# A change to a kernel

A Trainium2 kernel in Tile. Each change is traced through the code before it is run; then its result is given, and at the end why.

## The reference

~~~python
import jax, jax.numpy as jnp
from jax import lax
import numpy as np
D_MODEL = 1024
BATCH = 1
SEQ = 2048
DEPTH = 1
CHUNK = 64
Q_BLOCK = 128
NORM_EPS = 1e-6
MASK_VALUE = -1e30
TINY = 1e-30
MIX_WIDTH = D_MODEL
HGRN_HEADS = 4
HGRN_WIDTH = MIX_WIDTH // 4
HGRN_KEY_DIM = HGRN_WIDTH // HGRN_HEADS
HGRN_VAL_DIM = HGRN_WIDTH // HGRN_HEADS
POOL_WINDOWS = (2, 4, 8, 16)
POOL_GROUPS = len(POOL_WINDOWS)
POOL_WIDTH = MIX_WIDTH // 4
POOL_GROUP_DIM = POOL_WIDTH // POOL_GROUPS
FOX_HEADS = 8
FOX_WIDTH = MIX_WIDTH // 2
FOX_HEAD_DIM = FOX_WIDTH // FOX_HEADS
IN_WIDTHS = (HGRN_WIDTH, HGRN_WIDTH, HGRN_WIDTH, HGRN_WIDTH,
             POOL_WIDTH, POOL_WIDTH,
             FOX_WIDTH, FOX_WIDTH, FOX_WIDTH, FOX_WIDTH, FOX_HEADS)
IN_WIDTH = int(sum(IN_WIDTHS))
IN_SPLIT_POINTS = tuple(int(v) for v in np.cumsum(IN_WIDTHS)[:-1])
kernel_name = "hybrid_hgrn2_pool_fox_stream_encoder"
def _rmsnorm(x, g):
    xf = x.astype(jnp.float32)
    y = xf * lax.rsqrt(jnp.mean(xf * xf, axis=-1, keepdims=True) + NORM_EPS)
    return (y * g.astype(jnp.float32)).astype(x.dtype)
def _hgrn2_chunkwise(q, k, v, log_f):
    B, T, H, dk = q.shape
    dv = v.shape[-1]
    n = T // CHUNK
    def to_chunks(a):
        return a.astype(jnp.float32).reshape(B, n, CHUNK, H, a.shape[-1]).transpose(1, 0, 3, 2, 4)
    qc, kc, vc, gc = to_chunks(q), to_chunks(k), to_chunks(v), to_chunks(log_f)
    pos = jnp.arange(CHUNK)
    causal = (pos[:, None] >= pos[None, :])[:, :, None]
    causal_f = causal.astype(jnp.float32)
    def step(S, inp):
        qi, ki, vi, gi = inp
        b = jnp.cumsum(gi, axis=2)
        diff = b[:, :, :, None, :] - b[:, :, None, :, :]
        decay = jnp.exp(jnp.where(causal, diff, 0.0)) * causal_f
        attn = jnp.einsum('bhtd,bhsd,bhtsd->bhts', qi, ki, decay)
        o = (jnp.einsum('bhts,bhsv->bhtv', attn, vi)
             + jnp.einsum('bhtd,bhdv->bhtv', qi * jnp.exp(b), S))
        b_last = b[:, :, -1, :]
        S = (jnp.exp(b_last)[..., None] * S
             + jnp.einsum('bhsd,bhsv->bhdv', ki * jnp.exp(b_last[:, :, None, :] - b), vi))
        return S, o
    S0 = jnp.zeros((B, H, dk, dv), jnp.float32)
    _, o = lax.scan(step, S0, (qc, kc, vc, gc))
    return o.transpose(1, 0, 3, 2, 4).reshape(B, T, H, dv)
def _multiscale_pool(u):
    B, T, _ = u.shape
    uf = u.astype(jnp.float32).reshape(B, T, POOL_GROUPS, POOL_GROUP_DIM)
    cs = jnp.pad(jnp.cumsum(uf, axis=1), ((0, 0), (1, 0), (0, 0), (0, 0)))
    t = jnp.arange(T, dtype=jnp.float32)
    outs = []
    for g, w in enumerate(POOL_WINDOWS):
        c = cs[:, :, g]
        upper = c[:, 1:]
        lower = jnp.pad(c[:, :T + 1 - w], ((0, 0), (w - 1, 0), (0, 0)))
        count = jnp.minimum(t + 1.0, float(w))[None, :, None]
        outs.append((upper - lower) / count - uf[:, :, g])
    return jnp.stack(outs, axis=2)
def _forgetting_attention(q, k, v, log_f):
    B, T, H, D = q.shape
    c = jnp.cumsum(log_f, axis=1).transpose(0, 2, 1)
    scale = D ** -0.5
    outs = []
    for i in range(T // Q_BLOCK):
        q0, q1 = i * Q_BLOCK, (i + 1) * Q_BLOCK
        s = jnp.einsum('bqhd,bkhd->bhqk', q[:, q0:q1], k[:, :q1]).astype(jnp.float32) * scale
        mask = (q0 + jnp.arange(Q_BLOCK))[:, None] >= jnp.arange(q1)[None, :]
        bias = jnp.where(mask, c[:, :, q0:q1, None] - c[:, :, None, :q1], 0.0)
        p = jax.nn.softmax(jnp.where(mask, s + bias, MASK_VALUE), axis=-1)
        outs.append(jnp.einsum('bhqk,bkhd->bqhd', p.astype(v.dtype), v[:, :q1]))
    return jnp.concatenate(outs, axis=1)
def setup_inputs(seed: int = 0) -> dict:
    key = jax.random.key(seed)
    ks = jax.random.split(key, 11)
    f32 = jnp.float32
    x = jax.random.normal(ks[0], (BATCH, SEQ, D_MODEL), f32)
    lower_bounds = jax.random.normal(ks[1], (DEPTH, HGRN_WIDTH), f32)
    pre_norm_g = 1.0 + 0.05 * jax.random.normal(ks[2], (DEPTH, D_MODEL), f32)
    w_in = jax.random.normal(ks[3], (DEPTH, D_MODEL, IN_WIDTH), f32) * D_MODEL ** -0.5
    hgrn_norm_g = 1.0 + 0.05 * jax.random.normal(ks[4], (DEPTH, HGRN_WIDTH), f32)
    fox_f_bias = jax.random.uniform(ks[5], (DEPTH, FOX_HEADS), f32, minval=1.0, maxval=4.0)
    pool_w = jax.random.normal(ks[6], (DEPTH, POOL_GROUPS, POOL_GROUP_DIM, POOL_GROUP_DIM), f32) * POOL_GROUP_DIM ** -0.5
    pool_scale = jax.random.uniform(ks[7], (DEPTH, POOL_WIDTH), f32, minval=0.5, maxval=1.5)
    w_out = jax.random.normal(ks[8], (DEPTH, MIX_WIDTH, D_MODEL), f32) * MIX_WIDTH ** -0.5
    post_norm_g = 1.0 + 0.05 * jax.random.normal(ks[9], (DEPTH, D_MODEL), f32)
    return {"x": x, "lower_bounds": lower_bounds, "pre_norm_g": pre_norm_g, "w_in": w_in,
            "hgrn_norm_g": hgrn_norm_g, "fox_f_bias": fox_f_bias, "pool_w": pool_w,
            "pool_scale": pool_scale, "w_out": w_out, "post_norm_g": post_norm_g}
def reference(x, lower_bounds, pre_norm_g, w_in, hgrn_norm_g, fox_f_bias, pool_w, pool_scale, w_out, post_norm_g):
    B, T, _ = x.shape
    p = jax.nn.softmax(lower_bounds.astype(jnp.float32), axis=0)
    lbs = jnp.cumsum(p, axis=0) - p[0]
    for l in range(DEPTH):
        h = _rmsnorm(x, pre_norm_g[l])
        proj = jnp.einsum('btd,de->bte', h, w_in[l])
        q_a, f_a, i_a, g_a, u_b, g_b, q_c, k_c, v_c, g_c, f_c = jnp.split(proj, IN_SPLIT_POINTS, axis=-1)
        lb = lbs[l]
        z = f_a.astype(jnp.float32)
        f_gate = lb + (1.0 - lb) * jax.nn.sigmoid(z)
        log_f_a = jnp.log(jnp.maximum(f_gate, TINY))
        k_a = (1.0 - lb) * jax.nn.sigmoid(-z)
        hshape = (B, T, HGRN_HEADS, HGRN_KEY_DIM)
        o_a = _hgrn2_chunkwise(jax.nn.silu(q_a).reshape(hshape), k_a.reshape(hshape),
                               i_a.reshape(B, T, HGRN_HEADS, HGRN_VAL_DIM), log_f_a.reshape(hshape))
        o_a = _rmsnorm(o_a, hgrn_norm_g[l].reshape(HGRN_HEADS, HGRN_VAL_DIM)).reshape(B, T, HGRN_WIDTH)
        o_a = o_a.astype(x.dtype) * jax.nn.silu(g_a)
        pooled = _multiscale_pool(u_b)
        o_b = jnp.einsum('btgc,gcd->btgd', pooled, pool_w[l].astype(jnp.float32)).reshape(B, T, POOL_WIDTH)
        o_b = (o_b * pool_scale[l].astype(jnp.float32)).astype(x.dtype) * jax.nn.silu(g_b)
        log_f_c = jax.nn.log_sigmoid((f_c + fox_f_bias[l]).astype(jnp.float32))
        fshape = (B, T, FOX_HEADS, FOX_HEAD_DIM)
        o_c = _forgetting_attention(q_c.reshape(fshape), k_c.reshape(fshape), v_c.reshape(fshape), log_f_c)
        o_c = o_c.reshape(B, T, FOX_WIDTH).astype(x.dtype) * jax.nn.silu(g_c)
        mixed = jnp.concatenate([o_a, o_b, o_c], axis=-1)
        y = jnp.einsum('bte,ed->btd', mixed, w_out[l])
        x = x + _rmsnorm(y, post_norm_g[l])
    return x
_drawn_inputs = setup_inputs
def setup_inputs(seed=0):
    import zlib
    import numpy as np
    out = dict(_drawn_inputs(seed))
    spreads = {}
    factors = {}
    for name, (base, spread) in spreads.items():
        noise = np.random.default_rng([zlib.crc32(name.encode()), seed]).standard_normal(out[name].shape)
        drawn = base * np.exp(spread * noise) if base else spread * noise
        out[name] = __import__('jax').numpy.asarray(drawn.astype(out[name].dtype))
    for name, factor in factors.items():
        out[name] = (out[name] * factor).astype(out[name].dtype)
    return out
~~~

## The kernel

This version passes the check below. Parts that the changes do not touch are left out, as marked.

~~~python
import math
from contextlib import ExitStack
import concourse.bass as bass
import concourse.tile as tile
from concourse import mybir
from concourse.bass import ds, ts
from concourse.masks import make_identity
from concourse._compat import with_exitstack
F16 = mybir.dt.float16
BF16 = mybir.dt.bfloat16
F32 = mybir.dt.float32
I32 = mybir.dt.int32
I8 = mybir.dt.int8
AF = mybir.ActivationFunctionType
ALU = mybir.AluOpType
AX = mybir.AxisListType
PSUM = bass.MemoryType.PSUM
T = 2048
D = 1024
P = 128
NT = T // P
KC = D // P
GT = 512
NG = T // GT
EPS = 1e-6
TINY = 1e-30
SW = 256.0
SH = 16.0
INV = 1.0 / (SW * SH)
SM = 16.0
SV = 16.0
LEVELS = (64, 32, 16, 8, 4, 2)
WK = 2
NQ = 4
LEAD = 6
LAG = 3
GCPRE = 8
RATE = 0.67
POOL_LV = (64, 32, 16, 8, 4, 2)
LOGP = math.log(256.0)
NEG = -1e30
QA, FA, IA, GA, UB, GB, QC, KCOL, VC, GC, FC = (
    0, 256, 512, 768, 1024, 1280, 1536, 2048, 2560, 3072, 3584)
@with_exitstack
def kernel_body(
    ctx: ExitStack,
    tc: tile.TileContext,
    x, lower_bounds, pre_norm_g, w_in, hgrn_norm_g, fox_f_bias,
    pool_w, pool_scale, w_out, post_norm_g,
    out,
):
    nc = tc.nc
    V, S, G, PE = nc.vector, nc.scalar, nc.gpsimd, nc.tensor
    xf = x[0]
    outf = out[0]
    win = w_in[0]
    wout = w_out[0]
    cp = ctx.enter_context(tc.tile_pool(name="cp", bufs=1))
    spool = ctx.enter_context(tc.tile_pool(name="spool", bufs=3))
    S.preload_act_table_set("natural_log_exp_and_others")
    idf = cp.tile([P, P], F32, tag="idf", name="idf")
    make_identity(nc, idf)
    cneg = cp.tile([P, 8], F32, tag="cneg", name="cneg")
    G.memset(cneg, -0.5)
    g256 = cp.tile([P, KC], F32, tag="g256", name="g256")
    nc.scalar.dma_start(g256, pre_norm_g.rearrange("o (k p) -> p (o k)", p=P), allow_slow_non_contiguous=True)
    V.tensor_scalar(g256, g256, SW, None, op0=ALU.mult)
    fcs = cp.tile([P, NT, 8], F32, tag="fcs", name="fcs")
    chi = cp.tile([P, P], F16, tag="chi", name="chi")
    clo = cp.tile([P, P], F16, tag="clo", name="clo")
    biasg = cp.tile([P, NG, P], F32, tag="biasg", name="biasg")
    cref8 = cp.tile([P, NG, 8], F32, tag="cref8", name="cref8")
    qh_d = tc.dram_tile([4, P, T], F16, name="qh_d")
    ql_d = tc.dram_tile([4, P, T], F16, name="ql_d")
    kh_d = tc.dram_tile([4, P, T], F16, name="kh_d")
    kl_d = tc.dram_tile([4, P, T], F16, name="kl_d")
    na_d = tc.dram_tile([T, 256], F32, name="na_d")
    gc_d = tc.dram_tile([T, 512], F32, name="gc_d")
# ... lines 79 to 85 left out
    hpool = phA.enter_context(tc.tile_pool(name="hpool", bufs=1, reuse_waits="tile"))
    wpool = phA.enter_context(tc.tile_pool(name="wpool", bufs=3, reuse_waits="tile"))
    phP = ExitStack()
    psA = phP.enter_context(tc.tile_pool(name="psA", bufs=1, space=PSUM, reuse_waits="tile"))
    hTh = hpool.tile([P, KC, T], F16, tag="hTh", name="hTh")
    hTl = hpool.tile([P, KC, T], F16, tag="hTl", name="hTl")
    def pj(name):
        return psA.tile([P, 512], F32, tag="pj", name=name, bufs=2)
    def pm(name):
        return psA.tile([P, 512], F32, tag="pm", name=name, bufs=6)
    def load_w(segs, name, pool=None, hi_eng=None):
        n = sum(w for _, w in segs)
        pool = pool or wpool
        wh = pool.tile([P, KC, n], F16, tag="wh", name=f"wh_{name}")
        wl = pool.tile([P, KC, n], F16, tag="wl", name=f"wl_{name}")
        for q in range(KC // WK):
            st = wpool.tile([P, WK, n], F32, tag="wst", name=f"wst_{name}_{q}", bufs=3)
# ... lines 103 to 107 left out
            for kk in range(WK):
                k = q * WK + kk
                if hi_eng is None:
                    S.activation(wh[:, k, :], st[:, kk, :], AF.Copy, bias=0.0, scale=g256[:, k:k + 1])
                else:
                    hi_eng.tensor_scalar(wh[:, k, :], st[:, kk, :], g256[:, k:k + 1], 1.0, op0=ALU.mult, op1=ALU.mult)
                V.scalar_tensor_tensor(wl[:, k, :], st[:, kk, :], g256[:, k:k + 1], wh[:, k, :],
                                       op0=ALU.mult, op1=ALU.subtract)
        return wh, wl
    def proj_cm(ps, w, c0, g):
        wh, wl = w
        tok = ds(g * GT, GT)
        i = 0
        for a, b in ((wh, hTh), (wl, hTh), (wh, hTl)):
            for k in range(KC):
                PE.matmul(ps, a[:, k, c0:c0 + P], b[:, k, tok], start=i == 0, stop=i == 3 * KC - 1)
                i += 1
    def proj_tm(ps, w, c0, n, t):
        wh, wl = w
        tok = ds(t * P, P)
        i = 0
        for k in range(KC):
            for a, b in ((hTh, wh), (hTh, wl), (hTl, wh)):
                PE.matmul(ps, a[:, k, tok], b[:, k, c0:c0 + n], start=i == 0, stop=i == 3 * KC - 1)
                i += 1
    def x_load(xpool, t, tag="xt"):
        xt = (xpool if tag == "xt" else ap).tile([P, D], F32, tag=tag, name=f"xt{t}", bufs=1 if tag == "xt" else 2)
        nc.sync.dma_start(xt, xf[t * P:(t + 1) * P, :])
        ss = xpool.tile([P, 4], F32, tag="ss", name=f"ss{t}", bufs=2)
        xh = xpool.tile([P, D], F16, tag="xh", name=f"xh{t}", bufs=2)
        xl = xpool.tile([P, D], F16, tag="xl", name=f"xl{t}", bufs=2)
        S.activation(xh.bitcast(BF16), xt, AF.Square, bias=0.0, scale=1.0, accum_out=ss[:, 0:1])
        V.tensor_scalar(ss[:, 1:2], ss[:, 0:1], 1.0 / (D * SH * SH), EPS / (SH * SH),
                        op0=ALU.mult, op1=ALU.add)
        G.tensor_tensor(ss[:, 2:3], ss[:, 1:2], cneg[:, 0:1], op=ALU.pow)
        S.activation(xh, xt, AF.Copy, bias=0.0, scale=ss[:, 2:3])
        V.scalar_tensor_tensor(xl, xt, ss[:, 2:3], xh, op0=ALU.mult, op1=ALU.subtract)
        tok = ds(t * P, P)
# ... lines 146 to 148 left out
    ap = xs.enter_context(tc.tile_pool(name="apool", bufs=2, side="right", reuse_waits="tile"))
    def tok_i(t, wi, va):
        tt = t % 4
        pi = pj(f"pi{t}")
        proj_tm(pi[:, :264], wi, 0, 264, t)
        S.activation(va[:, tt, :], pi[:, :256], AF.Copy, bias=0.0, scale=INV)
        S.activation(fcs[:, t, :], pi[:, 256:264], AF.Copy, bias=0.0, scale=INV)
    def t512(tag, nm, bufs=2):
        return ap.tile([P, GT], F32, tag=tag, name=nm, bufs=bufs)
    def tmp(nm):
        return t512("tmp", nm, 4)
    def hgrn_f(g, ct, wf):
# ... lines 161 to 164 left out
        S.activation(E, pf, AF.Abs, bias=0.0, scale=INV)
        S.activation(z, pf, AF.Copy, bias=0.0, scale=INV)
        S.activation(E, E, AF.Exp, bias=0.0, scale=-1.0)
        S.activation(E, E, AF.Ln, bias=1.0, scale=1.0)
# ... lines 169 to 171 left out
        S.activation(z, z, AF.Exp, bias=0.0, scale=1.0)
        k = t512("k", f"k{u}")
        G.tensor_scalar(k, z, lbt[:, 4 + ct:5 + ct], 1.0, op0=ALU.mult, op1=ALU.mult)
        V.tensor_scalar(E, sg, -43.0, None, op0=ALU.max)
        S.activation(E, E, AF.Exp, bias=0.0, scale=-1.0)
        S.activation(E, E, AF.Ln, bias=lbt[:, 4 + ct:5 + ct], scale=lbt[:, 2 + ct:3 + ct])
        V.tensor_tensor(E, E, sg, op=ALU.add)
        V.tensor_scalar(E, E, lbt[:, 6 + ct:7 + ct], None, op0=ALU.max)
        b = t512("b", f"b{u}")
        V.tensor_tensor_scan(b, d0, E, initial=0.0, op0=ALU.mult, op1=ALU.add)
# ... lines 182 to 186 left out
        S.activation(k_d, lfo, AF.Exp, bias=0.0, scale=-1.0)
        S.activation(q_d, lfo, AF.Exp, bias=0.0, scale=1.0)
# ... lines 189 to 192 left out
        S.activation(kk, kk, AF.Exp, bias=0.0, scale=1.0)
        G.tensor_tensor(kk, kk, k, op=ALU.mult)
        e = t512("qhat", f"qhat{u}")
        S.activation(e, b, AF.Exp, bias=0.0, scale=1.0)
        el = ap.tile([P, 4], F32, tag="el", name=f"el{u}", bufs=2)
        V.tensor_copy(el, e.rearrange("p (n t) -> p n t", t=P)[:, :, P - 1])
        return dict(k=k, b=b, qd=q_d, kd=k_d, kk=kk, qh=e, el=el)
    def hgrn_q(g, ct, wq, f):
# ... lines 201 to 205 left out
        S.activation(th, th, AF.Exp, bias=0.0, scale=-1.0)
        V.tensor_scalar(th, th, 1.0, None, op0=ALU.add)
        V.reciprocal(th, th)
        qs = t512("qs", f"qs{u}")
# ... lines 210 to 213 left out
    def hgrn_unit(g, ct, feats, va):
# ... lines 215 to 217 left out
        at = ap.tile([P, 2, 4, P], F32, tag="at", name=f"at{u}", bufs=2)
        for hh in range(2):
            r = ds(64 * hh, 64)
            pd = pm(f"pd{u}_{hh}")
            for tt in range(4):
                tok = ds(tt * P, P)
                PE.matmul(pd[:, tok], f["kd"][r, tok], f["qd"][r, tok], start=tt == 0, stop=tt == 3, skip_group_check=True)
            V.tensor_tensor(at[:, hh], pd.rearrange("p (t s) -> p t s", t=4),
                            mdiag.unsqueeze(1).to_broadcast([P, 4, P]), op=ALU.mult)
        pk = pm(f"pk{u}")
        for tt in range(4):
            PE.transpose(pk[:, tt * P:(tt + 1) * P], f["kk"][:, tt * P:(tt + 1) * P], idf)
        khT = t512("khT", f"khT{u}", 1)
        S.activation(khT, pk, AF.Copy, bias=0.0, scale=1.0)
        yield "B"
        for li, h in enumerate(LEVELS):
            X = t512("X", f"X{u}_{h}", 4)
            Z = Zs[zc[0] % NZ]
# ... lines 236 to 239 left out
            mid = bv[:, :, 0, h - 1:h].to_broadcast([P, n, h])
            E1 = G if h in POOL_LV else V
            E1.tensor_tensor(Xv[:, :, 1, :], bv[:, :, 1, :], mid, op=ALU.subtract)
            E1.tensor_tensor(Xv[:, :, 0, :], mid, bv[:, :, 0, :], op=ALU.subtract)
# ... lines 244 to 253 left out
            for tt in range(4):
                PE.matmul(plv[:, tt].rearrange("p u c -> p (u c)"), X[:, tt * P:(tt + 1) * P], Z[:, tt].rearrange("p u c -> p (u c)"),
                          start=tt == 0, stop=tt == 3, skip_group_check=True)
            nb = 64 // h
            for hh in range(2):
# ... lines 259 to 261 left out
            if li == 1:
                pu = pm(f"pu{u}")
                for tt in range(4):
                    PE.matmul(pu[:, tt * P:(tt + 1) * P], khT[:, tt * P:(tt + 1) * P], va[:, tt, ct * P:(ct + 1) * P],
                              start=tt == 0, stop=tt == 3, skip_group_check=True)
                olds = []
                for tt in range(4):
# ... lines 269 to 276 left out
            if li == 3:
                po = pm(f"po{u}")
                for tt in range(4):
                    PE.matmul(po[:, tt * P:(tt + 1) * P], f["qh"][:, tt * P:(tt + 1) * P], olds[tt], start=tt == 0, stop=False,
                              skip_group_check=True)
            if li % 2 == 1:
                yield "L"
        for tt in range(4):
            for hh in range(2):
                c = 64 * hh
                PE.matmul(po[:, tt * P + c:tt * P + c + 64], at[:, hh, tt, :], va[:, tt, ct * P + c:ct * P + c + 64],
                          start=False, stop=(tt == 3 and hh == 1), skip_group_check=True)
        sq = tmp(f"sq{u}")
        S.activation(sq, po, AF.Square, bias=0.0, scale=1.0)
        rs = ap.tile([P, 16], F32, tag="rs", name=f"rs{u}", bufs=2)
# ... lines 292 to 297 left out
        nc.sync.dma_start(na_d[g * GT:(g + 1) * GT, ct * P:(ct + 1) * P].rearrange("(t p) c -> p t c", p=P),
                          ma.rearrange("p (t c) -> p t c", t=4))
        yield "D"
    def split(pool, src, scale, nm, n=GT):
        hi = pool.tile([P, GT], F16, tag="sph", name=f"{nm}h")[:, :n]
        lo = pool.tile([P, GT], F16, tag="spl", name=f"{nm}l")[:, :n]
        S.activation(hi, src, AF.Copy, bias=0.0, scale=scale)
        if scale == 1.0:
            V.tensor_tensor(lo, src, hi, op=ALU.subtract)
        else:
            V.scalar_tensor_tensor(lo, src, scale, hi, op0=ALU.mult, op1=ALU.subtract)
        return hi, lo
    def store_cm(src, ct, g):
        for v, dst in zip(split(spool, src, 1.0, f"mb{ct}_{g}_"), (bh_d, bl_d)):
            nc.sync.dma_start(dst[4 * g:4 * g + 4, :, ct, :].rearrange("t p c -> p t c"),
                              v.rearrange("p (t c) -> p t c", t=4))
    def store_tm(src, slot, g):
        for v, dst in zip(split(spool, src, 1.0, f"mx{slot}_{g}_"), (mh_d, ml_d)):
            nc.sync.dma_start(dst[g * GT:(g + 1) * GT, slot * P:(slot + 1) * P].rearrange("(t p) c -> p t c", p=P),
                              v.rearrange("p (t c) -> p t c", t=4))
    def kq_chunk(nm, half, c, g, w, hd, ld):
        ps = pj(f"p{nm}{half}{c}{g}")
        proj_cm(ps, w, c * P, g)
        hi, lo = split(spool, ps, INV, f"{nm}{half}{c}{g}")
        ct = 2 * half + c
        nc.sync.dma_start(hd[ct, :, g * GT:(g + 1) * GT], hi)
        nc.sync.dma_start(ld[ct, :, g * GT:(g + 1) * GT], lo)
    def kq_blocks():
        todo = [("k", KCOL, 1, kh_d, kl_d), ("q", QC, 0, qh_d, ql_d), ("q", QC, 1, qh_d, ql_d)]
        ws = [load_w([(todo[0][1] + 256, 256)], "k1")]
        yield
        for n, (nm, base, half, hd, ld) in enumerate(todo):
            if n + 1 < len(todo):
                nx = todo[n + 1]
                ws.append(load_w([(nx[1] + 256 * nx[2], 256)], f"{nx[0]}{nx[2]}"))
            else:
                ws.append(load_w([(GA, 256)], "ga"))
            for c in range(2):
                for g in range(NG):
                    kq_chunk(nm, half, c, g, ws[n], hd, ld)
                    yield
        state["wga"] = ws[-1]
    xstk = ExitStack()
    gwp = xstk.enter_context(tc.tile_pool(name="gwp", bufs=1, side="right", reuse_waits="tile"))
    xpool = xstk.enter_context(tc.tile_pool(name="xpool", bufs=2, side="right", reuse_waits="tile"))
    units = [(g, ct) for g in range(NG) for ct in range(2)]
    def new_tokens(g):
        return ap.tile([P, 4, 256], F32, tag="va", name=f"va{g}", bufs=2)
# ... lines 346 to 356 left out
    lbt = ap.tile([P, 8], F32, tag="lbt", name="lbt", bufs=1)
    nc.sync.dma_start(lbt[:, 0:2], lower_bounds.rearrange("o (c p) -> p (o c)", p=P), allow_slow_non_contiguous=True)
    lb_e = ap.tile([P, 2], F32, tag="lb_e", name="lb_e", bufs=1)
    V.tensor_tensor(lb_e, lbt[:, 0:2], lbt[:, 0:2], op=ALU.subtract)
    S.activation(lb_e, lb_e, AF.Exp, bias=0.0, scale=1.0)
    lb_r = ap.tile([P, 2], F32, tag="lb_r", name="lb_r", bufs=1)
# ... lines 363 to 365 left out
    V.tensor_scalar(lbt[:, 4:6], lbt[:, 2:4], -1.0, 1.0, op0=ALU.mult, op1=ALU.add)
    V.tensor_scalar(lb_e, lbt[:, 2:4], 2.0 ** -50, None, op0=ALU.max)
    V.tensor_scalar(lb_r, lbt[:, 2:4], TINY, 2.0 ** -50, op0=ALU.max, op1=ALU.min)
    S.activation(lb_e, lb_e, AF.Ln, bias=0.0, scale=1.0)
    S.activation(lb_r, lb_r, AF.Ln, bias=0.0, scale=2.0 ** 50)
    V.tensor_tensor(lbt[:, 6:8], lb_e, lb_r, op=ALU.add)
    d0 = ap.tile([P, GT], F32, tag="d0", name="d0", bufs=1)
    G.memset(d0, 1.0)
    G.memset(d0.rearrange("p (n t) -> p n t", t=P)[:, :, 0:1], 0.0)
    odd = ap.tile([P, 2], F32, tag="odd", name="odd", bufs=1)
# ... lines 376 to 378 left out
    for h in LEVELS:
        m = ap.tile([P, 64], I8, tag=f"m{h}", name=f"m{h}", bufs=1)
# ... lines 381 to 387 left out
    mdiag = ap.tile([P, P], F32, tag="mdiag", name="mdiag", bufs=1)
# ... lines 389 to 395 left out
    idh = cp.tile([P, P], F16, tag="idh", name="idh")
    V.tensor_copy(idh, idf)
    idb = cp.tile([P, P], BF16, tag="idb", name="idb")
    V.tensor_copy(idb, idf)
    negq = cp.tile([P, P], BF16, tag="negq", name="negq")
# ... lines 401 to 403 left out
    negk = cp.tile([P, P], BF16, tag="negk", name="negk")
# ... lines 405 to 407 left out
    NS = 5
    Sst, Scur = [], [0, 0]
    for ct in range(2):
        Sst.append([])
        for i in range(NS):
            s0 = ap.tile([P, P], F32, tag=f"S{ct}_{i}", name=f"S{ct}_{i}", bufs=1)
            V.memset(s0, 0.0)
            Sst[ct].append(s0)
    NZ = 3
    Zs = []
    for i in range(NZ):
        z = ap.tile([P, 4, 2, 64], F32, tag=f"Z{i}", name=f"Z{i}", bufs=1)
# ... lines 420 to 427 left out
    x_load(xpool, 7)
    prev = None
    kq = None
    for n, (g, ct) in enumerate(units):
        nxt = units[n + 1] if n + 1 < len(units) else None
        def fill(j):
            if ct == 0 and g + 1 < NG:
# ... lines 435 to 440 left out
            elif ct == 1:
                if j % 2 == 0:
                    kq_chunk("k", 0, j // 2, g, wk0, kh_d, kl_d)
                elif g + 2 < NG:
                    x_load(xpool, 4 * (g + 2) + 2 + j // 2)
            else:
                next(kq)
        gen = hgrn_unit(g, ct, feats, toks[g])
        if n == 5:
            kq = kq_blocks()
            next(kq)
        if nxt:
            feats[nxt] = hgrn_f(nxt[0], nxt[1], wf)
        else:
            next(kq)
        if prev:
            next(prev)
        if nxt:
            hgrn_q(nxt[0], nxt[1], wq, feats[nxt])
        else:
            next(kq)
        next(gen)
        fill(0)
        fill(1)
        next(gen)
        fill(2)
        next(gen)
        fill(3)
        next(gen)
        prev = gen
    next(kq)
    next(kq)
    next(prev)
    xstk.close()
    xs.close()
    vp = ctx.enter_context(tc.tile_pool(name="vp", bufs=1, side="right", reuse_waits="tile"))
    Vt = vp.tile([P, NT, 8, 130], F16, tag="Vt", name="Vt")
    G.memset(Vt[:, :, :, 64:65], SV)
    K2, KA = [None] * NG, [None] * NG
    for c in range(2):
        K2[c] = vp.tile([P, 8, GT], F16, tag=f"K2_{c}", name=f"K2_{c}")
        KA[c] = vp.tile([P, 8, GT], F16, tag=f"KA_{c}", name=f"KA_{c}")
    QMs, QQs, QBs = [], [], []
    for i in range(NQ):
        qm = vp.tile([P, GT], F16, tag=f"QM{i}", name=f"QM{i}")
        G.memset(qm[64:68], 256.0)
        G.memset(qm[64:66], 0.0)
        qb = vp.tile([P, GT], F16, tag=f"QB{i}", name=f"QB{i}")
        G.memset(qb[64:68], 0.0)
        QMs.append(qm)
        QBs.append(qb)
        QQs.append(vp.tile([P, GT], F16, tag=f"QQ{i}", name=f"QQ{i}"))
    bs = ExitStack()
    fp = bs.enter_context(tc.tile_pool(name="fpool", bufs=1, side="right", reuse_waits="tile"))
    def fgates():
        fb = fp.tile([P, 8], F32, tag="fb", name="fb")
        nc.sync.dma_start(fb, fox_f_bias[0:1, :].to_broadcast([P, 8]))
        iot = fp.tile([P, P], I32, tag="iot", name="iot")
        G.iota(iot, pattern=[[1, P]], base=P, channel_multiplier=-1)
        V.tensor_scalar(iot, iot, 7, None, op0=ALU.bitwise_and)
        dlt = fp.tile([P, P], F32, tag="dlt", name="dlt")
        V.tensor_scalar(dlt, iot, 0, None, op0=ALU.is_equal)
        A0 = fp.tile([P, P], F32, tag="A0", name="A0")
        G.affine_select(out=A0, in_=dlt, pattern=[[1, P]], compare_op=ALU.is_ge, fill=0.0, base=-8, channel_multiplier=-1)
        V.tensor_tensor(fcs, fcs, fb.unsqueeze(1).to_broadcast([P, NT, 8]), op=ALU.add)
        fz = fcs.rearrange("p n h -> p (n h)")
        ea = fp.tile([P, P], F32, tag="ea", name="ea")
        S.activation(ea, fz, AF.Abs, bias=0.0, scale=1.0)
        S.activation(ea, ea, AF.Exp, bias=0.0, scale=-1.0)
        S.activation(ea, ea, AF.Ln, bias=1.0, scale=1.0)
        V.scalar_tensor_tensor(ea, fz, 0.0, ea, op0=ALU.min, op1=ALU.subtract)
        Bs, Ls = [], []
        for g in range(NG):
            Bg = fp.tile([P, P], F32, tag=f"B{g}", name=f"B{g}")
            G.affine_select(out=Bg, in_=dlt, pattern=[[0, P]], compare_op=ALU.is_ge, fill=0.0,
                            base=32 * g - 1, channel_multiplier=-1)
            Lg = fp.tile([P, P], F32, tag=f"L{g}", name=f"L{g}")
# ... lines 518 to 520 left out
        ones = fp.tile([P, P], F32, tag="ones", name="ones")
        G.memset(ones, 1.0)
        yield
        p1 = pm("fT")
        PE.transpose(p1[:, :P], ea, idf)
        lfT = fp.tile([P, P], F32, tag="lfT", name="lfT")
        V.tensor_copy(lfT, p1[:, :P])
        cw = fp.tile([P, P], F32, tag="cw", name="cw")
        V.tensor_tensor_scan(cw, ones, lfT, initial=0.0, op0=ALU.mult, op1=ALU.add)
        totb = fp.tile([P, P], F32, tag="totb", name="totb")
        V.tensor_scalar(totb, ones, cw[:, P - 1:P], None, op0=ALU.mult)
        yield
        pdl = pm("dl")
        pcr = pm("cr")
        for g in range(NG):
            PE.matmul(pdl[:, g:g + 1], Ls[g], totb[:, 0:1], start=g == 0, stop=g == NG - 1, skip_group_check=True)
            PE.matmul(pcr[:, 8 * g:8 * g + 8], totb, Bs[g][:, 0:8], start=g == 0, stop=g == NG - 1, skip_group_check=True)
        dl = fp.tile([P, NG], F32, tag="dl", name="dl")
        V.tensor_copy(dl, pdl[:, :NG])
        V.tensor_scalar(cref8.rearrange("p g h -> p (g h)"), pcr[:, :32], 8.0, None, op0=ALU.mult)
        crs = []
        for g in range(NG):
            cr = fp.tile([P, P], F32, tag=f"crel{g}", name=f"crel{g}")
            V.tensor_scalar(cr, cw, dl[:, g:g + 1], None, op0=ALU.add)
            crs.append(cr)
        c32 = fp.tile([P, P], F32, tag="c32", name="c32")
        V.tensor_scalar(c32, crs[0], -1.0 / 32, None, op0=ALU.mult)
        V.tensor_copy(chi, c32)
        V.tensor_tensor(clo, c32, chi, op=ALU.subtract)
        for i, src in enumerate((chi, clo)):
            nc.sync.dma_start(c_d[i].rearrange("h (t c) -> t h c", c=P), src)
        yield
        pb = pm("pbias")
        for g in range(NG):
            PE.transpose(pb[:, g * P:(g + 1) * P], crs[g], idf)
        V.tensor_scalar(biasg.rearrange("p g c -> p (g c)"), pb, -1.0, LOGP, op0=ALU.mult, op1=ALU.add)
        yield
    fg = fgates()
    i = 0
    for _ in kq:
        if i % 3 == 0:
            next(fg, None)
        i += 1
    for _ in fg:
        pass
    bs.close()
    bp = bs.enter_context(tc.tile_pool(name="bpool", bufs=2, side="right", reuse_waits="tile"))
    pscl = bp.tile([P, 2], F32, tag="pscl", name="pscl", bufs=1)
    nc.sync.dma_start(pscl, pool_scale.rearrange("o (c p) -> p (o c)", p=P), allow_slow_non_contiguous=True)
    V.tensor_scalar(pscl, pscl, SM * INV * 0.5, None, op0=ALU.mult)
    def kload(c):
        G.memset(KA[c][64:68], 256.0)
        tok = ds(c * GT, GT)
        nc.sync.dma_start(KA[c][66:68], c_d[:, :, tok])
        nc.sync.dma_start(KA[c][0:64], kh_d[:, :, tok].rearrange("c (e p) t -> p (c e) t", p=64))
        nc.sync.dma_start(K2[c][0:64], kh_d[:, :, tok].rearrange("c (e p) t -> p (c e) t", p=64))
        nc.sync.dma_start(K2[c][64:128], kl_d[:, :, tok].rearrange("c (e p) t -> p (c e) t", p=64))
    def v_block(half):
        w = load_w([(VC + 256 * half, 256)], f"v{half}") if half else wv0
        for t in range(NT):
            ps = pj(f"pv{half}_{t}")
            proj_tm(ps[:, :256], w, 0, 256, t)
            pv = ps[:, :256].rearrange("p (h d) -> p h d", d=64)
            vh = Vt[:, t, 4 * half:4 * half + 4, 0:64]
            S.activation(vh, pv, AF.Copy, bias=0.0, scale=INV * SV)
            V.scalar_tensor_tensor(Vt[:, t, 4 * half:4 * half + 4, 65:129], pv, INV * SV, vh, op0=ALU.mult, op1=ALU.subtract)
            yield
    def pool_block(wu, wgb):
        later = None
        for ct in range(2):
            pw = bp.tile([P, P], F32, tag="pw", name=f"pw{ct}", bufs=2)
            V.memset(pw, 0.0)
            for q in range(2):
                nc.sync.dma_start(pw[64 * q:64 * q + 64, 64 * q:64 * q + 64], pool_w[0, 2 * ct + q])
            wins = (2, 4) if ct == 0 else (8, 16)
            cor = bp.tile([P, 16], F32, tag="cor", name=f"cor{ct}", bufs=2)
            G.iota(cor, pattern=[[1, 16]], base=1, channel_multiplier=0, allow_small_or_imprecise_dtypes=True)
            invw = bp.tile([P, 1], F32, tag="invw", name=f"invw{ct}", bufs=2)
            for q in range(2):
# ... lines 600 to 602 left out
            V.reciprocal(cor, cor)
            carry = None
            for g in range(NG):
                pu = pj(f"pu{ct}{g}")
                proj_cm(pu, wu, ct * P, g)
                ut = bp.tile([P, 16 + GT], F32, tag="ut", name=f"ut{ct}{g}", bufs=2)
                if g == 0:
                    V.memset(ut[:, 0:16], 0.0)
                else:
                    V.tensor_copy(ut[:, 0:16], carry[:, GT:GT + 16])
                S.activation(ut[:, 16:], pu, AF.Copy, bias=0.0, scale=INV)
                carry = ut
                cur, n = ut, 16 + GT
                accs = {}
                wd = 1
                while wd < wins[1]:
                    nx = bp.tile([P, 16 + GT], F32, tag=f"acc{wd.bit_length() % 2}", name=f"acc{ct}{g}_{wd}", bufs=1)
# ... lines 620 to 624 left out
                po = bp.tile([P, GT], F32, tag="po", name=f"po{ct}{g}", bufs=2)
# ... lines 626 to 633 left out
                gt = bp.tile([P, GT], F32, tag="gtb", name=f"gtb{ct}{g}", bufs=2)
# ... lines 635 to 638 left out
                def later(ct=ct, g=g, po=po, gt=gt, pw=pw):
                    pp = pm(f"pp{ct}{g}")
                    PE.matmul(pp, pw, po, start=True, stop=True)
                    mb = bp.tile([P, GT], F32, tag="mb", name=f"mb{ct}{g}", bufs=1)
                    V.scalar_tensor_tensor(mb, pp, pscl[:, ct:ct + 1], gt, op0=ALU.mult, op1=ALU.mult)
                    store_cm(mb, ct, g)
                yield
        yield
        later()
    wv0 = load_w([(VC, 256)], "v0")
    gnb = bp.tile([P, 256], F32, tag="gnb", name="gnb", bufs=1)
    nc.sync.dma_start(gnb, hgrn_norm_g[0:1, :].to_broadcast([P, 256]))
    V.tensor_scalar(gnb, gnb, SM * INV * 0.5, None, op0=ALU.mult)
    for t in range(NT):
        rows = slice(t * P, (t + 1) * P)
        na = bp.tile([P, 256], F32, tag="na", name=f"na{t}", bufs=2)
# ... lines 655 to 657 left out
        ga = bp.tile([P, 256], F32, tag="ga", name=f"ga{t}", bufs=1)
# ... lines 659 to 665 left out
        for _ in v_block(half):
# ... lines 667 to 671 left out
    for _ in pool_block(wu, wgb):
# ... lines 673 to 676 left out
    wk = ctx.enter_context(tc.tile_pool(name="wk", bufs=2, side="right", reuse_waits="tile"))
    psB = ctx.enter_context(tc.tile_pool(name="psB", bufs=1, space=PSUM, reuse_waits="tile"))
    def bank(tag, name, bufs=2):
        return psB.tile([P, 512], F32, tag=tag, name=name, bufs=bufs)
    def gc_steps():
        for t in range(NT):
            for half in range(2):
                ps = bank("ty", f"pgc{half}_{t}")
                proj_tm(ps[:, :256], wgc[half], 0, 256, t)
                gt = spool.tile([P, 256], F32, tag="gtc", name=f"gtc{half}_{t}", bufs=2)
                S.activation(gt, ps[:, :256], AF.Tanh, bias=0.0, scale=INV * 0.5)
                V.scalar_tensor_tensor(gt, gt, 1.0, ps[:, :256], op0=ALU.add, op1=ALU.mult)
                nc.sync.dma_start(gc_d[t * P:(t + 1) * P, 256 * half:256 * half + 256], gt)
                yield
    lz = {}
    def open_late():
        phA.close()
        kp = ctx.enter_context(tc.tile_pool(name="kp", bufs=1, reuse_waits="tile"))
        for c in range(2, NG):
            K2[c] = kp.tile([P, 8, GT], F16, tag=f"K2_{c}", name=f"K2_{c}")
            KA[c] = kp.tile([P, 8, GT], F16, tag=f"KA_{c}", name=f"KA_{c}")
        lz["kp"] = kp
        lz["woh"] = kp.tile([P, KC, D], F16, tag="woh", name="woh")
        lz["wol"] = kp.tile([P, KC, D], F16, tag="wol", name="wol")
        lz["gpo"] = kp.tile([P, D], F32, tag="gpo", name="gpo")
    def late_loads():
        kp, woh, wol = lz["kp"], lz["woh"], lz["wol"]
        kload(2)
        for k in range(KC):
            st = kp.tile([P, D], F32, tag="xr", name=f"wo{k}", bufs=2)
            kr = (0, 1, 4, 5, 6, 7, 2, 3)[k]
            nc.sync.dma_start(st, wout[kr * P:(kr + 1) * P, :])
            S.activation(woh[:, k, :], st, AF.Copy, bias=0.0, scale=SW)
            V.scalar_tensor_tensor(wol[:, k, :], st, SW, woh[:, k, :], op0=ALU.mult, op1=ALU.subtract)
            yield
        nc.sync.dma_start(lz["gpo"], post_norm_g[0:1, :].to_broadcast([P, D]))
        kload(3)
        yield
    order = [(g, h) for g in range(NG) for h in range(8)]
    def max_steps():
        for n, (g, h) in enumerate(order):
            i = n % NQ
            r = slice(64 * (h % 2), 64 * (h % 2) + 64)
            tok = ds(g * GT, GT)
            nc.sync.dma_start(QMs[i][0:64], qh_d[h // 2, r, tok])
            nc.sync.dma_start(QQs[i][0:64], qh_d[h // 2, r, tok])
            nc.sync.dma_start(QQs[i][64:128], qh_d[h // 2, r, tok])
            nc.sync.dma_start(QBs[i][0:64], ql_d[h // 2, r, tok])
            M = wk.tile([P, 4, 4], F32, tag="M", name=f"M{g}_{h}", bufs=2) if g else None
            Mf = wk.tile([P, 4], F32, tag="Mf", name=f"Mf{g}_{h}", bufs=2)
            for qi in range(4):
                for c in range(g + 1):
                    last = c == g
                    w = (qi + 1) * P if last else GT
                    mx = bank("mx", f"mx{g}_{h}_{qi}_{c}")
                    PE.matmul(mx[:, :w], QMs[i][:68, qi * P:(qi + 1) * P], KA[c][:68, h, :w], start=True, stop=not last)
                    if last:
                        PE.matmul(mx[:, w - P:w], idb, negq, start=False, stop=True)
                    dst = M[:, qi, c:c + 1] if g else Mf[:, qi:qi + 1]
                    V.tensor_reduce(dst, mx[:, :w], op=ALU.max, axis=AX.X)
                    yield n
            if g > 0:
                V.tensor_reduce(Mf, M[:, :, :g + 1], op=ALU.max, axis=AX.X)
            V.tensor_scalar(Mf, Mf, cref8[:, g, h:h + 1], -1.0 / 256, op0=ALU.add, op1=ALU.mult)
            Mc = wk.tile([P, 4, 2], F16, tag="Mc", name=f"Mc{g}_{h}", bufs=2)
            V.tensor_copy(Mc[:, :, 0], Mf)
            V.tensor_tensor(Mc[:, :, 1], Mf, Mc[:, :, 0], op=ALU.subtract)
            yield n
            pt = bank("ty", f"mt{g}_{h}")
            for qi in range(4):
                PE.matmul(pt[64:66, qi * P:(qi + 1) * P], Mc[:, qi, :], idh, start=qi == 0, stop=qi == 3, skip_group_check=True)
            S.activation(QBs[i][64:66], pt[64:66], AF.Copy, bias=0.0, scale=1.0)
            yield n + 1
    def scores(n, g, h, j):
        i = n % NQ
        q0 = max(0, j - 4 * g)
        off = q0 * P
        diag = j >= 4 * g
        c, jj = j // 4, j % 4
        st = bank("st", f"st{g}_{h}_{j}")
        PE.matmul(st[:, off:], K2[c][:, h, jj * P:(jj + 1) * P], QQs[i][:, off:], start=True, stop=False)
        PE.matmul(st[:, off:], KA[c][:68, h, jj * P:(jj + 1) * P], QBs[i][:68, off:], start=False, stop=not diag)
        if diag:
            PE.matmul(st[:, off:off + P], idb, negk, start=False, stop=True)
        pf = wk.tile([P, GT], F32, tag="pf", name=f"pf{g}_{h}_{j}", bufs=3)
        ph = wk.tile([P, GT], F16, tag="ph", name=f"ph{g}_{h}_{j}", bufs=5)
        pl = wk.tile([P, GT], F16, tag="pl", name=f"pl{g}_{h}_{j}", bufs=4)
        bias = biasg[:, g, 8 * j + h:8 * j + h + 1]
        k = state["step"] % 4
        state["step"] += 1
        S.activation(pf[:, off:], st[:, off:], AF.Exp, bias=bias, scale=0.125)
        if k % 2 == 0:
            G.tensor_scalar(ph[:, off:], pf[:, off:], 1.0, 1.0, op0=ALU.mult, op1=ALU.mult)
        else:
            S.activation(ph[:, off:], st[:, off:], AF.Exp, bias=bias, scale=0.125)
        (G if k == 1 else V).tensor_tensor(pl[:, off:], pf[:, off:], ph[:, off:], op=ALU.subtract)
        return ph, pl, q0
    def values(n, g, h, j, ph, pl, q0):
        if j == 0:
            state[n] = bank("o", f"o{g}_{h}")
        po = state[n]
        pov = po[:, :260].rearrange("p (q d) -> p q d", d=65)
        for qi in range(q0, 4):
            qs = slice(qi * P, (qi + 1) * P)
            PE.matmul(pov[:, qi, :], ph[:, qs], Vt[:, j, h, 0:65], start=(j == 0 and qi == 0), stop=False, skip_group_check=True)
            PE.matmul(pov[:, qi, 0:64], ph[:, qs], Vt[:, j, h, 65:129], start=False, stop=False, skip_group_check=True)
            PE.matmul(pov[:, qi, :], pl[:, qs], Vt[:, j, h, 0:65], start=False, stop=(j == 4 * g + qi), skip_group_check=True)
        if j < 4 * g + 3:
            return
        if h % 2 == 0:
            state["oc"] = wk.tile([P, 4, P], F32, tag="oc", name=f"oc{g}_{h}", bufs=2)
            state["gt"] = wk.tile([P, 4, P], F32, tag="gt", name=f"gtl{g}_{h}", bufs=1)
            nc.sync.dma_start(state["gt"], gc_d[g * GT:(g + 1) * GT, (h // 2) * P:(h // 2 + 1) * P].rearrange("(q p) c -> p q c", p=P))
        oc, gt = state["oc"], state["gt"]
        rl = wk.tile([P, 4], F32, tag="rl", name=f"rl{g}_{h}", bufs=2)
        V.reciprocal(rl, pov[:, :, 64])
        V.tensor_scalar(rl, rl, SM * INV * 0.5, None, op0=ALU.mult)
        cs = slice(64 * (h % 2), 64 * (h % 2) + 64)
        V.tensor_tensor(oc[:, :, cs], pov[:, :, 0:64], rl.unsqueeze(2).to_broadcast([P, 4, 64]), op=ALU.mult)
# ... lines 796 to 799 left out
    def out_tile(t, tags):
        kp, woh, wol, gpo = lz["kp"], lz["woh"], lz["wol"], lz["gpo"]
        mh = kp.tile([P, KC, P], F16, tag="mh", name=f"mh{t}", bufs=2)
        ml = kp.tile([P, KC, P], F16, tag="ml", name=f"ml{t}", bufs=2)
# ... lines 804 to 806 left out
        ss = kp.tile([P, 4], F32, tag="oss", name=f"oss{t}", bufs=2)
        xr = kp.tile([P, D], F32, tag="xr", name=f"xr{t}", bufs=2)
        nc.sync.dma_start(xr, xf[t * P:(t + 1) * P, :])
        yt = kp.tile([P, D], F32, tag="yt", name=f"yt{t}", bufs=2)
        yield
        for q in range(2):
            py = bank(tags[q], f"y{t}_{q}")
            i = 0
            cs = slice(512 * q, 512 * q + 512)
            for k in range(KC):
                for a, b in ((mh, woh), (mh, wol), (ml, woh)):
                    PE.matmul(py, a[:, k, :], b[:, k, cs], start=i == 0, stop=i == 3 * KC - 1)
                    i += 1
                if k < KC - 1:
                    yield
            junk = kp.tile([P, GT], BF16, tag="junk", name=f"ojunk{t}_{q}", bufs=1)
            S.activation(junk, py, AF.Square, bias=0.0, scale=1.0, accum_out=ss[:, q:q + 1])
            V.tensor_tensor(yt[:, cs], py, gpo[:, cs], op=ALU.mult)
            yield
        V.tensor_tensor(ss[:, 2:3], ss[:, 0:1], ss[:, 1:2], op=ALU.add)
        V.tensor_scalar(ss[:, 2:3], ss[:, 2:3], 1.0 / D, EPS * (SM * SW) ** 2, op0=ALU.mult, op1=ALU.add)
        G.tensor_tensor(ss[:, 3:4], ss[:, 2:3], cneg[:, 0:1], op=ALU.pow)
        V.scalar_tensor_tensor(yt, yt, ss[:, 3:4], xr, op0=ALU.mult, op1=ALU.add)
        nc.sync.dma_start(outf[t * P:(t + 1) * P, :], yt)
    def out_steps():
        for t in range(NT):
            tail = t >= NT - 4
            tags = (("ty", "ty"), ("st", "st"), ("mx", "mx"), ("o", "o"))[t % 4] if tail else ("ty", "ty")
            while t // 4 >= state["done"]:
                yield False
            for _ in out_tile(t, tags):
                yield True
    state["done"] = 0
    maxs = max_steps()
    outs = out_steps()
    loads = iter(())
    gcs = gc_steps()
    pend = []
    durs = [4 * g + 4 for g, h in order]
    starts = [sum(durs[:n]) for n in range(len(order))]
    deadlines = []
    for n in range(len(order)):
        d0_ = durs[max(n - 1, 0)]
        y = durs[n] + 2
        for k in range(y):
            deadlines.append(starts[n] - d0_ - LEAD + (k + 1) * d0_ / y)
    credit = 0.0
    def pop_value():
        a = pend.pop(0)
        values(*a)
        n, g, h, j = a[:4]
        if h == 7 and j == 4 * g + 3:
            state["closing"] = (state["step"] + 10, g)
    for _ in range(GCPRE):
        next(gcs)
    step = 0
    for n, (g, h) in enumerate(order):
        for j in range(4 * g + 4):
            while deadlines and deadlines[0] <= step:
                deadlines.pop(0)
                next(maxs)
            pend.append((n, g, h, j) + scores(n, g, h, j))
            if gcs is not None:
                if next(gcs, 0) == 0:
                    gcs = None
                    open_late()
                    loads = late_loads()
            elif step % 2 == 0:
                next(loads, None)
            if "closing" in state and state["step"] >= state["closing"][0]:
                state["done"] = state.pop("closing")[1] + 1
            credit += RATE
            while credit >= 1.0:
                credit -= 1.0
                if not next(outs, False):
                    credit = 0.0
            if len(pend) > LAG:
                pop_value()
            step += 1
    while pend:
        pop_value()
    state["done"] = NG
    for _ in outs:
        pass
_INS = ['x', 'lower_bounds', 'pre_norm_g', 'w_in', 'hgrn_norm_g', 'fox_f_bias', 'pool_w', 'pool_scale', 'w_out', 'post_norm_g']
_OUTS = [((1, 2048, 1024), 'float32')]
def kernel(**inputs):
    import numpy as _np
    import concourse.bacc as _bacc
    import concourse.tile as _tile
    from concourse import mybir as _mybir
    from concourse.bass_utils import run_bass_kernel_spmd as _run
    nc = _bacc.Bacc("TRN2", target_bir_lowering=False, num_devices=1)
    arrays, args = {}, []
    for name in _INS:
        a = _np.ascontiguousarray(inputs[name])
        arrays[f"in_{name}_dram"] = a
        args.append(nc.dram_tensor(f"in_{name}_dram", a.shape, _mybir.dt.from_np(a.dtype), kind="ExternalInput").ap())
    for i, (shape, dtype) in enumerate(_OUTS):
        dt = _mybir.dt.from_np(_np.dtype(dtype))
        args.append(nc.dram_tensor(f"out_{i}_dram", shape, dt, kind="ExternalOutput").ap())
    with _tile.TileContext(nc) as tc:
        kernel_body(tc, *args)
    r = _run(nc, [arrays], core_ids=[0])
    got = tuple(r.results[0][f"out_{i}_dram"] for i in range(len(_OUTS)))
    return got[0]
~~~

## The check

Each version is built for the chip and then run in the instruction-level simulator with its race detector on. The run must end, and the outputs must be finite and agree with the reference within bounds. A version can fail by a data race, a semaphore race, a deadlock, NaN or inf, wrong values, a read of memory that it has not written, or a refusal by the build. The simulator fills memory that was never written with NaN and refuses most reads of bytes that still belong to an earlier tile. Tile gives a tile its slot at its first write; tiles of one tag take their slots in the order in which the code first writes them, while other ready work may be reordered; a deadlock over slots is found when the kernel is built. The race detector takes semaphore waits and drains, with what follows from them, as order. Queue order serves between TensorE's matmuls and transposes, except in the row-tile case below; on another engine it does not order a compute instruction's write after an earlier compute instruction's read, whatever the distance. It also counts as data races, when nothing orders them, two engines on one PSUM bank and 32-partition quadrant, reads included; two matmuls from different row tiles of one tiling mode into one bank and quadrant; and two Pool instructions in which different Q7 cores both read or both write the same 16 partitions, the cores being counted from each operand's start partition. A wait on an engine's compute instruction covers its earlier compute instructions. Most reads of SBUF or PSUM bytes last written under another tensor's name are refused, padding included.

## Change 1, to the kernel above

~~~diff
--- before.py
+++ after.py
@@ -33,6 +33,7 @@
 WK = 2
 NQ = 4
 LEAD = 6
+MTL = 2
 LAG = 3
 GCPRE = 8
 RATE = 0.67
@@ -724,6 +725,7 @@
             nc.sync.dma_start(QBs[i][0:64], ql_d[h // 2, r, tok])
             M = wk.tile([P, 4, 4], F32, tag="M", name=f"M{g}_{h}", bufs=2) if g else None
             Mf = wk.tile([P, 4], F32, tag="Mf", name=f"Mf{g}_{h}", bufs=2)
+            left = MTL if n else 0
             for qi in range(4):
                 for c in range(g + 1):
                     last = c == g
@@ -734,6 +736,9 @@
                         PE.matmul(mx[:, w - P:w], idb, negq, start=False, stop=True)
                     dst = M[:, qi, c:c + 1] if g else Mf[:, qi:qi + 1]
                     V.tensor_reduce(dst, mx[:, :w], op=ALU.max, axis=AX.X)
+                    left -= 1
+                    if left == 0:
+                        mt()
                     yield n
             if g > 0:
                 V.tensor_reduce(Mf, M[:, :, :g + 1], op=ALU.max, axis=AX.X)
@@ -742,11 +747,15 @@
             V.tensor_copy(Mc[:, :, 0], Mf)
             V.tensor_tensor(Mc[:, :, 1], Mf, Mc[:, :, 0], op=ALU.subtract)
             yield n
-            pt = bank("ty", f"mt{g}_{h}")
-            for qi in range(4):
-                PE.matmul(pt[64:66, qi * P:(qi + 1) * P], Mc[:, qi, :], idh, start=qi == 0, stop=qi == 3, skip_group_check=True)
-            S.activation(QBs[i][64:66], pt[64:66], AF.Copy, bias=0.0, scale=1.0)
-            yield n + 1
+            def mt(g=g, h=h, i=i, Mc=Mc):
+                pt = bank("ty", f"mt{g}_{h}")
+                for qi in range(4):
+                    PE.matmul(pt[64:66, qi * P:(qi + 1) * P], Mc[:, qi, :], idh, start=qi == 0, stop=qi == 3,
+                              skip_group_check=True)
+                S.activation(QBs[i][64:66], pt[64:66], AF.Copy, bias=0.0, scale=1.0)
+        for _ in range(MTL):
+            yield n
+        mt()
     def scores(n, g, h, j):
         i = n % NQ
         q0 = max(0, j - 4 * g)
@@ -847,7 +856,7 @@
     deadlines = []
     for n in range(len(order)):
         d0_ = durs[max(n - 1, 0)]
-        y = durs[n] + 2
+        y = durs[n] + 1 + (MTL + 1 if n == len(order) - 1 else 0)
         for k in range(y):
             deadlines.append(starts[n] - d0_ - LEAD + (k + 1) * d0_ / y)
     credit = 0.0
@@ -864,7 +873,7 @@
         for j in range(4 * g + 4):
             while deadlines and deadlines[0] <= step:
                 deadlines.pop(0)
-                next(maxs)
+                next(maxs, None)
             pend.append((n, g, h, j) + scores(n, g, h, j))
             if gcs is not None:
                 if next(gcs, 0) == 0:
~~~

### Trace

1. The hunks in order.
- `MTL = 2`: a new constant.
- `left = MTL if n else 0`: a counter per head in `max_steps`.
- `left -= 1; if left == 0: mt()`: calls the closure inside the `qi`/`c` loop.
- `def mt(...)`: wraps the four matmuls into `pt[64:66]` (PSUM tag "ty", bufs 2) and the copy into `QBs[i][64:66]`; it reads `Mc` (tag "Mc", bufs 2). The `yield n + 1` goes. A tail of two yields and a last `mt()` is added.
- `y = durs[n] + 1 + ...`: changes the number and values of the deadlines.
- `next(maxs, None)`: tolerates the end of the generator.

2. Which `mt` is called, and how often? For n = 0, `left` runs -1, -2, -3, -4 and never equals 0, so the undefined name is not touched. For n ≥ 1, `left` is 1 after the first reduce and 0 after the second. The `mt` then bound is that of head n-1, with `g`, `h`, `i`, `Mc` frozen as defaults. Each head has at least four reduces, so the call always happens once. Head 31 is served by the final `mt()`.

3. Do deadlines and yields match? Head n yields 4(g+1) = `durs[n]` times in the loop and once after `Mc`: `durs[n] + 1`. Head 31 has 16 + 1 + 3 = 20 deadlines: 17 for its yields, 2 for the tail yields, and one that runs `mt()` and ends the generator, which `None` absorbs. The deadlines of head n end at `starts[n] - 6`, where those of head n+1 begin, so the list is sorted and head n's deadlines drive head n's yields.

4. `scores(n)` reads `QBs[i][:68, off:]`, first at step `starts[n]`. Is `mt` of head n written before that? It runs at deadline k = 1 of head n+1: `starts[n+1] - durs[n] - 6 + 2*durs[n]/y = starts[n] - 6 + 2*durs[n]/y`.
- Head 0: head 1 has -6 + 8/5 = -4.4, popped at step 0 by the `while` that stands above `scores`.
- Head 7: `starts[7]` = 28, y = 9: 22 + 8/9 = 22.9, step 23.
- Head 10: `starts[10]` = 48: 42 + 16/9 = 43.8, step 44.
- Head 30: starts are 0, 32, 96, 192 at g = 0..3, so `starts[30]` = 288; y = 20: 282 + 32/20 = 283.6, step 284.
- Head 31: the last deadline is 304 - 6 = 298, and the steps run to 319.
The largest fraction is 32/17 < 2, so the write leads the first read by four steps for every head after 0.

5. Does the late copy hit the wrong use of `QBs[i]`, with `i = n % 4`? The previous reader is `scores(n-4)`, whose last step is `starts[n-3] - 1`. With durations of 4, `mt(n)` falls at 4n - 4.4 and that step is 4n - 13, so the write follows it in code order. The next head on the buffer, n+4, loads rows 0:64 at its k = 0, about `starts[n+3] - 6`: for g = 0, 4n + 6 + 0.8, step 4n + 7, after the last read at 4n + 3. Tile draws the waits for these reads and writes from the access history of the one tile, so each `scores(n)` sees its own max rows.

6. For heads 0 to 30 the load deadline k = 0 moved from d0/(durs+2) to d0/(durs+1). For g = 0 it goes from 4/6 to 4/5, the same integer step; heads 0 and 1 both still load at step 0 into buffers 0 and 1. Is `KA[c]` loaded before the max pass reads it? Head 16 first runs at 96 - 8 - 6 + 8/13, step 83. `gc_steps` yields 32 times, 8 of them in `GCPRE`, so it ends at step 24; `open_late` fills `KA[2]`, and `kload(2)` is written at step 26. `kload(3)` is the ninth `next(loads)`, step 42, against step 175 for head 24. The calls for `kload(0)` and `kload(1)` are in lines left out.

7. `Mc` slots. `Mc(n-1)` is last read in `mt` during the second reduce step of head n; `Mc(n)` is first written after head n's loop. At most one earlier tile is live, and two slots exist. The `Mc` write on VectorE and its read by `PE.matmul` keep the same tile name, and all 128 x 4 x 2 elements are written by `tensor_copy` and `tensor_tensor`.

8. Tag "ty" has two slots and three users: `pgc`, `py`, `pt`. Can `pt` wait on a slot for ever? `pgc` is written and read within one `next(gcs)`. `py` stays open over the yields of the `k` loop, but its readers `S.activation(junk, py, ...)` and `V.tensor_tensor(yt...)` are written before the next `bank(tags[q], ...)`. Only one `out_tile` is in progress at a time. So when `mt` runs, at most one "ty" tile has readers still unwritten, and the other slot's readers precede `pt` in code. After `pt`, its only reader, the copy, is written at once. No cycle forms. The tail tags start only after `state["done"] = NG` or the closing of g = 3, past step 298.

9. Written-bits of `pt`. The Trainium skill's page "PSUM — Partial Sum Buffer" says a first matmul clears the bits of the whole bank on the quadrants it writes, and that later groups on disjoint columns then overwrite. `start=qi == 0` clears quadrant 64..95; qi = 1..3 write columns 128..511 with clear bits. All 512 columns of rows 64:66 are written before the copy. `pt` is its own live tile, hence its own bank, apart from `mx` and `py`.

10. Neighbours on TensorE. `mt` now follows the matmul into `mx` and precedes either another `mx` matmul or those of `scores`; these go to other banks. On slot reuse of "ty", the earlier tile's readers finish before `pt` is written, and they waited on that tile's matmuls. On ScalarE the copy sits between `Exp` calls on other banks; its write after the earlier PE reads of `QBs[i]` is a cross-engine dependency that Tile tracks.

11. Values and space. The arithmetic of `Mf`, `Mc` and the copy is unchanged; no tile is added and no tag grows. The interleaving of `outs` depends on `step` and `credit`, which the change leaves alone.

12. Weighing. No fault was found. The riskiest access is the read of `QBs[i][64:66]` in `scores` against the delayed copy; it is closed by the deadline formula, which puts `mt(n)` below `starts[n] - 4`, and for head 31 by the `MTL + 1` extra deadlines with `next(maxs, None)`. A small doubt remains over slot scheduling on "ty". The version is expected to pass.

Verdict before the run: it passes the check (chance of passing: 93 in 100).

### Result

The version passed the check.

## Why change 1 passed

A near version produced NaN or inf:

~~~text
NonfiniteError: ph3_7_12_16107 has 29266 nonfinite elements, 44.6563720703125%
~~~

From that version to this one:

~~~diff
--- before.py
+++ after.py
@@ -857,5 +857,5 @@
     for n in range(len(order)):
         d0_ = durs[max(n - 1, 0)]
-        y = durs[n] + 1 + (MTL if n == len(order) - 1 else 0)
+        y = durs[n] + 1 + (MTL + 1 if n == len(order) - 1 else 0)
         for k in range(y):
             deadlines.append(starts[n] - d0_ - LEAD + (k + 1) * d0_ / y)
~~~

The change could most easily have broken at the last head (g = 3, h = 7, n = 31). The rule comes from the code: the generator must be resumed once more than it yields for the code after its last `yield` to run.

Head 31 yields 16 times in the loop, once after `Mc`, and `MTL` = 2 times in the tail, 19 in all. The final `mt()` needs a 20th `next(maxs, None)`. The term `MTL + 1` gives y = 16 + 1 + 3 = 20, and the last deadline, 298, precedes `starts[31]` = 304.

The near version has y = 19, so the final `mt()` is never written. `QBs[3][64:66]` is written memory and still holds the max rows of head 27 (g = 3, h = 3). `scores` for head 31 therefore subtracts another head's maximum.

The message names `ph3_7_12`, a tile of exactly that head. With j = 12, `off` is 0, and 29266 of 128 x 512 = 65536 elements is the 44.66% reported. The likely mechanism is the `Exp` result overflowing the `F16` tile; the message does not state it.

For earlier heads, `mt` runs at `starts[n] - 6 + 2*durs[n]/y`, below `starts[n] - 4`. The kernel was not run on the chip.

The trace in hindsight. Step 3 decided it: it counted 17 yields, 2 tail yields and one further resume that runs `mt()`, 20 deadlines for head 31. Step 4 then placed each `mt` before the first read in `scores`.

Two statements are inexact, without effect on the verdict. In step 4 the lead of four steps is a minimum: head 7 has five (step 23 against 28) and head 31 has six (298 against 304). Step 10 is false for the final `mt()`: at step 298 it follows the matmuls of `values` from step 297, not a matmul into `mx`, and those too go to another bank.

Step 6 left open the calls `kload(0)` and `kload(1)`, which stand in lines left out, and did not guess at them. The pass settles the doubt in step 12 over the "ty" slots: the build found no deadlock and the detector reported no race.

To carry over. When work is moved behind the last `yield` of a generator driven by a counted list of deadlines, count the resumes for the final item: it needs one more than its yields. If that resume is missing, a reused buffer keeps an earlier item's data without any unwritten-read error.
